# A change to a kernel

A Trainium2 kernel in Tile. Each change is traced through the code before it is run; then its result is given, and at the end why.

## The inputs

From the reference program:

~~~python
D_MODEL = 1024
BATCH = 1
SEQ = 256
DEPTH = 1
D_RNN = 1024
RNN_BLOCKS = 16
RNN_BW = D_RNN // RNN_BLOCKS
CONV_W = 4
LRU_C = 8.0
N_HEADS = 16
N_KV = 4
HEAD_DIM = 64
GROUP = N_HEADS // N_KV
WINDOW = 128
BLOCK_Q = 128
Q_DIM = N_HEADS * HEAD_DIM
KV_DIM = N_KV * HEAD_DIM
N_EXPERTS = 32
TOP_K = 4
D_FF = 1024
SWIGLU_LIMIT = 7.0
SWIGLU_ALPHA = 1.702
MOE_BLOCK = 128
EPS = 1e-6
SPLITS = (D_RNN, D_RNN, Q_DIM, KV_DIM, KV_DIM, D_MODEL, D_MODEL)
D_IN = sum(SPLITS)
kernel_name = "hybrid_rglru_swa_sink_moe_block"
_drawn_inputs = setup_inputs
def setup_inputs(seed: int = 0) -> dict:
    key = jax.random.key(seed)
    ks = jax.random.split(key, 24)
    f32 = jnp.float32
    L = DEPTH
    def nrm(k, shape, scale):
        return jax.random.normal(k, shape, f32) * scale
    def gain(k, shape):
        return 1.0 + 0.05 * jax.random.normal(k, shape, f32)
    u = jax.random.uniform(ks[12], (L, D_RNN), f32, 0.9, 0.999)
    sig = u ** (1.0 / LRU_C)
    rg_lambda = jnp.log(sig) - jnp.log1p(-sig)
    return {
        "x": nrm(ks[0], (BATCH, SEQ, D_MODEL), 1.0),
        "c": nrm(ks[1], (BATCH, D_MODEL), 1.0),
        "w_ada": nrm(ks[2], (L, D_MODEL, 6 * D_MODEL), 0.5 * D_MODEL ** -0.5),
        "b_ada": nrm(ks[3], (L, 6 * D_MODEL), 0.02),
        "norm_pre_mix": gain(ks[4], (L, D_MODEL)),
        "norm_post_mix": gain(ks[5], (L, D_MODEL)),
        "norm_pre_ffn": gain(ks[6], (L, D_MODEL)),
        "norm_post_ffn": gain(ks[7], (L, D_MODEL)),
        "w_in": nrm(ks[8], (L, D_MODEL, D_IN), D_MODEL ** -0.5),
        "b_in": nrm(ks[9], (L, D_IN), 0.02),
        "conv_w": nrm(ks[10], (L, CONV_W, D_RNN), CONV_W ** -0.5),
        "conv_b": nrm(ks[11], (L, D_RNN), 0.02),
        "rg_w_a": nrm(ks[13], (L, RNN_BLOCKS, RNN_BW, RNN_BW), RNN_BW ** -0.5),
        "rg_b_a": nrm(ks[14], (L, D_RNN), 0.02),
        "rg_w_x": nrm(ks[15], (L, RNN_BLOCKS, RNN_BW, RNN_BW), RNN_BW ** -0.5),
        "rg_b_x": nrm(ks[16], (L, D_RNN), 0.02),
        "rg_lambda": rg_lambda,
        "attn_sinks": nrm(ks[17], (L, N_HEADS), 0.5),
        "w_o_rnn": nrm(ks[18], (L, D_RNN, D_MODEL), D_RNN ** -0.5),
        "w_o_attn": nrm(ks[19], (L, Q_DIM, D_MODEL), Q_DIM ** -0.5),
        "w_out": nrm(ks[20], (L, D_MODEL, D_MODEL), D_MODEL ** -0.5),
        "router_w": nrm(ks[21], (L, D_MODEL, N_EXPERTS), D_MODEL ** -0.5),
        "router_b": nrm(ks[22], (L, N_EXPERTS), 0.01),
        "moe_w1": nrm(jax.random.fold_in(ks[23], 0), (L, N_EXPERTS, D_MODEL, 2 * D_FF), D_MODEL ** -0.5),
        "moe_b1": nrm(jax.random.fold_in(ks[23], 1), (L, N_EXPERTS, 2 * D_FF), 0.02),
        "moe_w2": nrm(jax.random.fold_in(ks[23], 2), (L, N_EXPERTS, D_FF, D_MODEL), D_FF ** -0.5),
        "moe_b2": nrm(jax.random.fold_in(ks[23], 3), (L, N_EXPERTS, D_MODEL), 0.02),
    }
def setup_inputs(seed=0):
    import zlib
    import numpy as np
    out = dict(_drawn_inputs(seed))
    spreads = {}
    factors = {'norm_post_ffn': 4.123,
     'rg_b_a': 8.0,
     'rg_b_x': 8.0,
     'attn_sinks': 4.331,
     'router_b': 3.359,
     'moe_b1': 8.0,
     'moe_b2': 8.0}
    for name, (base, spread) in spreads.items():
        noise = np.random.default_rng([zlib.crc32(name.encode()), seed]).standard_normal(out[name].shape)
        drawn = base * np.exp(spread * noise) if base else spread * noise
        out[name] = __import__('jax').numpy.asarray(drawn.astype(out[name].dtype))
    for name, factor in factors.items():
        out[name] = (out[name] * factor).astype(out[name].dtype)
    return out
~~~

## The kernel

This version passes the check below.

~~~python
import math
from contextlib import ExitStack
import concourse.bass as bass
import concourse.tile as tile
from concourse import mybir
from concourse._compat import with_exitstack
F32 = mybir.dt.float32
I32 = mybir.dt.int32
AF = mybir.ActivationFunctionType
OP = mybir.AluOpType
AX = mybir.AxisListType
ENG = mybir.EngineType
P = 128
D = 1024
S = 256
KC = D // P
NH = 16
E = 32
CAP = 64
NR = S // CAP
EPS = 1e-6
LIMIT = 7.0
ALPHA = 1.702
RING = 15
AGAIN = 6
NEG = -1.0e30
BIG = 3.0e38
VEC = {}
_o = 0
for _n, _w in (("b_ada", 48), ("n_pre_mix", 8), ("n_post_mix", 8), ("n_pre_ffn", 8), ("n_post_ffn", 8),
               ("b_xr", 8), ("b_gr", 8), ("b_q", 8), ("b_k", 2), ("b_ga_r", 8), ("b_ga_a", 8),
               ("cw0", 8), ("cw1", 8), ("cw2", 8), ("cw3", 8), ("cb", 8), ("rba", 8), ("rbx", 8), ("lam", 8)):
    VEC[_n] = (_o, _w)
    _o += _w
NVEC = _o
ROWS = {"v": (0, 256), "sink": (256, 16), "rb": (272, 32)}
NROW = 304
@with_exitstack
def tile_hybrid_block(ctx: ExitStack, tc: tile.TileContext, x_in, xT, c, vecs, rows, w_ada, w_g1, w_qk, w_v, w_gate,
                      w_bd, w_or, w_oa, w_o, w_router, w1, b1, w2, b2, out):
    nc = tc.nc
    consts = ctx.enter_context(tc.tile_pool(name="consts", bufs=1))
    big = ctx.enter_context(tc.tile_pool(name="big", bufs=1))
    ring = ctx.enter_context(tc.tile_pool(name="ring", bufs=RING))
    sm = ctx.enter_context(tc.tile_pool(name="sm", bufs=2))
    psum = ctx.enter_context(tc.tile_pool(name="psum", bufs=1, space=bass.MemoryType.PSUM))
    before_experts = ExitStack()
    tmp = before_experts.enter_context(tc.tile_pool(name="tmp", bufs=12))
    ctx.enter_context(tc.manual_schedule())
    def wtile(src, shape, queue=nc.sync):
        t = ring.tile([P] + list(shape), F32, name="w", tag="w")
        queue.dma_start(out=t, in_=src)
        return t
    def rtile(shape, name):
        return ring.tile([P] + list(shape), F32, name=name, tag="w")
    def t2(shape=(512,), parts=P, name="t2"):
        return tmp.tile([parts] + list(shape), F32, name=name, tag="t2")
    def bank(tag, shape=(512,), parts=P):
        return psum.tile([parts] + list(shape), F32, name="bank_" + tag, tag=tag, bufs={"p": 3, "a": 5}[tag])
    cb = rtile((D,), "cb")
    nc.sync.dma_start(out=cb, in_=bass.AP(tensor=c.tensor, offset=c.offset, ap=[[0, P], [1, D]]))
    wada = [ring.tile([P, 2, D], F32, name="w", tag="w")]
    for n in range(2):
        nc.sync.dma_start(out=wada[0][:, n], in_=w_ada[0, :, n])
    vec = consts.tile([P, NVEC], F32, name="vec")
    nc.scalar.dma_start(out=vec, in_=vecs)
    x = big.tile([P, 2, D], F32, name="x", tag="x")
    for t in range(2):
        nc.sync.dma_start(out=x[:, t], in_=x_in[:, t])
    def v(name, j=None):
        o, w = VEC[name]
        return vec[:, o:o + w] if j is None else vec[:, o + j:o + j + 1]
    eps = consts.tile([P, 1], F32, name="eps")
    nc.vector.memset(eps, EPS)
    sc_ = rtile((D,), "sc_")
    nc.scalar.activation(sc_, cb, AF.Sigmoid)
    warm = consts.tile([P, 1], F32, name="warm")
    nc.scalar.activation(warm, eps, AF.Sqrt)
    nd0 = consts.tile([P, P], F32, name="nd0")
    nc.gpsimd.iota(nd0, pattern=[[1, P]], base=0, channel_multiplier=-1, allow_small_or_imprecise_dtypes=True)
    ident = consts.tile([P, P], F32, name="ident")
    nc.vector.tensor_scalar(ident, nd0, 0.0, None, op0=OP.is_equal)
    ones = consts.tile([P, P], F32, name="ones")
    nc.vector.memset(ones, 1.0)
    before = consts.tile([P, P], F32, name="before")
    nc.vector.tensor_scalar(before, nd0, 0.0, None, op0=OP.is_gt)
    nc.vector.tensor_tensor(sc_, cb, sc_, op=OP.mult)
    ada = consts.tile([P, 48], F32, name="ada")
    def ada_dot(wt, n, j):
        nc.vector.scalar_tensor_tensor(wt[:, n], wt[:, n], 1.0, sc_, op0=OP.mult, op1=OP.mult,
                                       accum_out=ada[:, j:j + 1])
    def rstd(ss, n):
        r = sm.tile([P, 2], F32, name="rs")
        nc.scalar.activation(r[:, :n], ss, AF.Sqrt, bias=eps, scale=1.0 / D)
        nc.vector.reciprocal(r[:, :n], r[:, :n])
        return r
    ssq = consts.tile([P, 2], F32, name="ssq")
    scb = consts.tile([P, KC], F32, name="scb")
    ada_dot(wada[0], 0, 0)
    ada_dot(wada[0], 1, 8)
    junk = rtile((2, D), "junk")
    nc.scalar.activation(junk[:, 0], x[:, 0], AF.Square, accum_out=ssq[:, 0:1])
    nc.vector.scalar_tensor_tensor(junk[:, 1], x[:, 1], 1.0, x[:, 1], op0=OP.mult, op1=OP.mult,
                                   accum_out=ssq[:, 1:2])
    rt = rstd(ssq, 2)
    rb = bank("p", (S,))
    for t in range(2):
        nc.tensor.transpose(rb[:, t * P:(t + 1) * P], rt[:, t:t + 1].to_broadcast([P, P]), ident)
    r1 = t2((S,))
    nc.scalar.activation(r1, rb, AF.Copy)
    o_, _ = VEC["b_ada"]
    nc.vector.tensor_scalar(scb, vec[:, o_ + 8:o_ + 16], 1.0, None, op0=OP.add)
    hT = big.tile([P, KC, S], F32, name="hT", tag="h")
    am = consts.tile([P, KC], F32, name="am")
    xr = big.tile([P, KC, S + 3], F32, name="xr", tag="A")
    nc.vector.memset(xr[:, :, 0:3], 0.0)
    g1b = [bank("p") for _ in range(3)] + [bank("a") for _ in range(5)]
    for k in range(KC):
        nc.sync.dma_start(out=hT[:, k], in_=xT[:, k])
        if k:
            wada.append(wtile(w_ada[k], (2, D)))
            ada_dot(wada[k], 0, k)
            ada_dot(wada[k], 1, 8 + k)
        wt = rtile((2048,), "w")
        for h in range(2):
            nc.sync.dma_start(out=wt[:, h * D:(h + 1) * D], in_=w_g1[k, :, h * D:(h + 1) * D])
        nc.vector.scalar_tensor_tensor(am[:, k:k + 1], ada[:, 8 + k:9 + k], scb[:, k:k + 1], v("n_pre_mix", k),
                                       op0=OP.add, op1=OP.mult)
        nc.vector.scalar_tensor_tensor(hT[:, k], hT[:, k], am[:, k:k + 1], r1, op0=OP.mult, op1=OP.mult)
        nc.vector.tensor_scalar(hT[:, k], hT[:, k], ada[:, k:k + 1], vec[:, o_ + k:o_ + k + 1], op0=OP.add,
                                op1=OP.add)
        for f in range(16):
            nc.tensor.matmul(g1b[f // 2][:, (f % 2) * S:(f % 2 + 1) * S], wt[:, f * P:(f + 1) * P], hT[:, k],
                             start=k == 0 and f % 2 == 0, stop=k == KC - 1, skip_group_check=True)
        if k == 1:
            row = consts.tile([P, NROW], F32, name="row")
            nc.scalar.dma_start(out=row, in_=bass.AP(tensor=rows.tensor, offset=rows.offset, ap=[[0, P], [1, NROW]]))
            rw = consts.tile([P, KC, E], F32, name="rw")
            nc.scalar.dma_start(out=rw, in_=w_router)
            wbd = wtile(w_bd, (2, KC, P), nc.scalar)
    iota = consts.tile([P, S], F32, name="iota")
    nc.gpsimd.iota(iota, pattern=[[1, S]], base=0, channel_multiplier=0, allow_small_or_imprecise_dtypes=True)
    kmq = t2((S,), name="kmq")
    nc.gpsimd.iota(kmq, pattern=[[1, S]], base=-P, channel_multiplier=-1, allow_small_or_imprecise_dtypes=True)
    nc.gpsimd.affine_select(out=nd0, in_=nd0, pattern=[[-1, P]], compare_op=OP.is_ge, fill=NEG, base=0,
                            channel_multiplier=1)
    nd1 = consts.tile([P, S], F32, name="nd1")
    nc.gpsimd.affine_select(out=nd1, in_=kmq, pattern=[[-1, S]], compare_op=OP.is_ge, fill=NEG, base=P,
                            channel_multiplier=1)
    nc.gpsimd.affine_select(out=nd1, in_=nd1, pattern=[[1, S]], compare_op=OP.is_ge, fill=NEG, base=-1,
                            channel_multiplier=-1)
    lt = consts.tile([P, 4, 8], F32, name="lt")
    nc.scalar.activation(lt[:, 0], v("lam"), AF.Abs)
    nc.scalar.activation(lt[:, 0], lt[:, 0], AF.Exp, scale=-1.0)
    nc.vector.tensor_scalar(lt[:, 1], lt[:, 0], 2.0, None, op0=OP.add)
    nc.vector.reciprocal(lt[:, 1], lt[:, 1])
    nc.vector.tensor_tensor(lt[:, 0], lt[:, 0], lt[:, 1], op=OP.mult)
    nc.vector.tensor_tensor(lt[:, 1], lt[:, 0], lt[:, 0], op=OP.mult)
    nc.vector.tensor_scalar(lt[:, 2], lt[:, 1], 1.0 / 17, 1.0 / 15, op0=OP.mult, op1=OP.add)
    for n in (13, 11, 9, 7, 5, 3, 1):
        nc.vector.tensor_tensor(lt[:, 2], lt[:, 2], lt[:, 1], op=OP.mult)
        nc.vector.tensor_scalar(lt[:, 2], lt[:, 2], 1.0 / n, None, op0=OP.add)
    nc.vector.scalar_tensor_tensor(lt[:, 2], lt[:, 2], 2.0, lt[:, 0], op0=OP.mult, op1=OP.mult)
    nc.vector.tensor_scalar(lt[:, 3], v("lam"), -1.0, 0.0, op0=OP.mult, op1=OP.max)
    nc.vector.tensor_tensor(lt[:, 2], lt[:, 2], lt[:, 3], op=OP.add)
    nc.vector.tensor_scalar(lt[:, 3], lt[:, 2], -8.0, None, op0=OP.mult)
    nc.vector.tensor_scalar(lt[:, 0], lt[:, 2], 8.0, None, op0=OP.mult)
    gr = big.tile([P, KC, S], F32, name="gr", tag="gr")
    qT = big.tile([P, KC, S], F32, name="qT", tag="q")
    kT = big.tile([P, 2, S], F32, name="kT", tag="k")
    vv = big.tile([P, 2, S], F32, name="vv", tag="v")
    def mm_pair(wt, rhs):
        b = bank("p", (2, S))
        for n in range(2):
            for k in range(KC):
                nc.tensor.matmul(b[:, n], wt[:, n, k], rhs[:, k], start=k == 0, stop=k == KC - 1)
        return b
    def mm_q(i):
        return mm_pair(wtile(w_qk[i], (2, KC, P)), hT)
    def ev_k(b):
        for n in range(2):
            nc.vector.tensor_scalar(kT[:, n], b[:, n], v("b_k", n), None, op0=OP.add)
    def ev_q(i, b):
        for n in range(2):
            nc.vector.tensor_scalar(qT[:, 2 * i + n], b[:, n], v("b_q", 2 * i + n), 0.125, op0=OP.add, op1=OP.mult)
    def mm_v():
        wt = wtile(w_v, (KC, S))
        b = bank("p", (2, S))
        for t in range(2):
            for k in range(KC):
                nc.tensor.matmul(b[:, t], hT[:, k, t * P:(t + 1) * P], wt[:, k], start=k == 0, stop=k == KC - 1)
        return b
    def ev_v(b):
        nc.vector.tensor_tensor(vv, b, row[:, None, 0:256].to_broadcast([P, 2, S]), op=OP.add)
    mgate = {}
    def mm_gate(i):
        return mm_pair(wtile(w_gate[i], (2, KC, P)), hT)
    def ev_gate(i, b):
        if i % 4 == 0:
            mgate[i // 4] = big.tile([P, KC, S], F32, name="mgate", tag="A" if i >= 4 else "sgr")
        for n in range(2):
            f = 2 * (i % 4) + n
            nc.vector.tensor_scalar(mgate[i // 4][:, f], b[:, n], v("b_ga_a" if i >= 4 else "b_ga_r", f), None,
                                    op0=OP.add)
    late = {}
    def ada_load(j):
        late[j] = wtile(w_ada[j], (2, D))
    def ada_run(j):
        for n in range(2):
            ada_dot(late[j], n, 2 * j + n)
    U = {}
    def conv(u):
        t = rtile((4, 2, S), "rnn")
        U[u] = [t[:, i] for i in range(4)]
        xc = U[u][0]
        for n in range(2):
            f = 2 * u + n
            nc.vector.tensor_scalar(xc[:, n], xr[:, f, 0:S], v("cw0", f), v("cb", f), op0=OP.mult, op1=OP.add)
            for w in range(1, 4):
                nc.vector.scalar_tensor_tensor(xc[:, n], xr[:, f, w:w + S], v(f"cw{w}", f), xc[:, n],
                                               op0=OP.mult, op1=OP.add)
    def rnn_gates(u):
        xc, r_, i_, a_ = U[u]
        ba, bx = bank("a", (2, S)), bank("a", (2, S))
        for n in range(2):
            f = 2 * u + n
            nc.tensor.matmul(ba[:, n], wbd[:, 0, f], xc[:, n], start=True, stop=True)
            nc.tensor.matmul(bx[:, n], wbd[:, 1, f], xc[:, n], start=True, stop=True)
        for n in range(2):
            f = 2 * u + n
            nc.scalar.activation(r_[:, n], ba[:, n], AF.Sigmoid, bias=v("rba", f))
            nc.scalar.activation(i_[:, n], bx[:, n], AF.Sigmoid, bias=v("rbx", f))
        nc.gpsimd.tensor_tensor(i_, xc, i_, op=OP.mult)
    def gelu(u):
        g = gr[:, 2 * u:2 * u + 2]
        z = t2((2, S))
        nc.vector.tensor_tensor(z, g, g, op=OP.mult)
        nc.vector.tensor_scalar(z, z, 0.044715, 1.0, op0=OP.mult, op1=OP.add)
        nc.gpsimd.tensor_tensor(z, z, g, op=OP.mult)
        nc.scalar.activation(z, z, AF.Sigmoid, scale=2.0 * math.sqrt(2.0 / math.pi))
        nc.gpsimd.tensor_tensor(g, z, g, op=OP.mult)
    def decay(u):
        xc, r_, i_, a_ = U[u]
        for n in range(2):
            f = 2 * u + n
            nc.scalar.activation(a_[:, n], r_[:, n], AF.Exp, scale=lt[:, 3, f:f + 1])
            nc.scalar.activation(r_[:, n], r_[:, n], AF.Tanh, scale=lt[:, 0, f:f + 1])
    def decay2(u):
        xc, r_, i_, a_ = U[u]
        z = t2((2, S))
        nc.vector.tensor_tensor(z, a_, a_, op=OP.mult)
        nc.vector.scalar_tensor_tensor(r_, z, 1.0, r_, op0=OP.add, op1=OP.mult)
    def mult_sqrt(u):
        nc.scalar.activation(U[u][1], U[u][1], AF.Sqrt)
    def scan(u):
        xc, r_, i_, a_ = U[u]
        nc.vector.memset(r_[:, :, 0:1], 1.0)
        nc.vector.tensor_tensor(i_, i_, r_, op=OP.mult)
        for n in range(2):
            nc.vector.tensor_tensor_scan(xc[:, n], a_[:, n], i_[:, n], 0.0, op0=OP.mult, op1=OP.add)
        g = gr[:, 2 * u:2 * u + 2]
        nc.vector.tensor_tensor(g, g, xc, op=OP.mult)
    slopes = [2.0 ** (-8.0 * (h + 1) / NH) for h in range(NH)]
    sink = row[:, 256:272]
    STEPS = ((0, (0, 1, 2, 3)), (1, (0, 1)), (1, (2, 3)))
    hold, mxs, nms, ess, dens = {}, {}, {}, {}, {}
    def att_mm(pr, st):
        blk, gs = STEPS[st]
        n = P * (blk + 1)
        bb = [bank("a", (len(gs), n)) for _ in range(2)]
        for i, g in enumerate(gs):
            for half in range(2):
                hs = slice(half * 64, (half + 1) * 64)
                nc.tensor.matmul(bb[half][:, i], qT[hs, pr * 4 + g, blk * P:(blk + 1) * P], kT[hs, pr, 0:n],
                                 start=True, stop=True)
        return bb
    def att_tile(pr, half, blk, g0):
        return hold[pr, half][:, blk + g0 // 2].rearrange("p (g n) -> p g n", n=P * (blk + 1))
    def att_max(pr, st, bb):
        if st == 0:
            for half in range(2):
                hold[pr, half] = rtile((3, 512), "att")
            mxs[pr] = sm.tile([P, 2, 8], F32, name="mx")
        blk, gs = STEPS[st]
        n = P * (blk + 1)
        nd = nd0 if blk == 0 else nd1
        for half in range(2):
            t = att_tile(pr, half, blk, gs[0])
            for i, g in enumerate(gs):
                nc.vector.scalar_tensor_tensor(t[:, i], nd[:, :n], slopes[pr * 8 + half * 4 + g], bb[half][:, i],
                                               op0=OP.mult, op1=OP.add)
            nc.vector.tensor_reduce(mxs[pr][:, blk, half * 4 + gs[0]:half * 4 + gs[0] + len(gs)], t, axis=AX.X,
                                    op=OP.max)
        if st == 2:
            skp = sink[:, None, pr * 8:pr * 8 + 8].to_broadcast([P, 2, 8])
            nms[pr], ess[pr], dens[pr] = [sm.tile([P, 2, 8], F32, name=n_) for n_ in ("nm", "es", "den")]
            nc.vector.tensor_tensor(mxs[pr], mxs[pr], skp, op=OP.max)
            nc.vector.tensor_scalar(nms[pr], mxs[pr], -1.0, None, op0=OP.mult)
            nc.vector.tensor_tensor(ess[pr], nms[pr], skp, op=OP.add)
    def att_exp(pr):
        nc.scalar.activation(ess[pr], ess[pr], AF.Exp)
        for half in range(2):
            for blk, gs in STEPS:
                t = att_tile(pr, half, blk, gs[0])
                for i, g in enumerate(gs):
                    h = half * 4 + g
                    nc.scalar.activation(t[:, i], t[:, i], AF.Exp, bias=nms[pr][:, blk, h:h + 1],
                                         accum_out=dens[pr][:, blk, h:h + 1])
    def att_norm(pr):
        den = dens[pr]
        nc.vector.tensor_tensor(den, den, ess[pr], op=OP.add)
        nc.vector.reciprocal(den, den)
        for blk, gs in STEPS:
            for half in range(2):
                t = att_tile(pr, half, blk, gs[0])
                h = half * 4 + gs[0]
                nc.gpsimd.tensor_tensor(t, t, den[:, blk, h:h + len(gs), None].to_broadcast(list(t.shape)), op=OP.mult)
    def att_turn(pr, blk):
        pTs = {}
        for kb in range(blk + 1):
            for half in range(2):
                b = bank("a", (4, P))
                for g in range(4):
                    t = att_tile(pr, half, blk, 0 if blk == 0 else g // 2 * 2)
                    gi = g if blk == 0 else g % 2
                    nc.tensor.transpose(b[:, g], t[:, gi, kb * P:(kb + 1) * P], ident)
                pT = pTs[kb, half] = t2((4, P))
                if half == 0:
                    nc.scalar.activation(pT, b, AF.Copy)
                else:
                    nc.vector.tensor_copy(pT, b)
        return pTs
    def att_apply(pr, blk, pTs):
        o = bank("a", (4, P))
        for kb in range(blk + 1):
            for half in range(2):
                kv = pr * 2 + half
                nc.tensor.matmul(o[half * 64:(half + 1) * 64], vv[:, kb, kv * 64:(kv + 1) * 64], pTs[kb, half],
                                 start=kb == 0, stop=kb == blk)
        nc.scalar.activation(qT[:, pr * 4:pr * 4 + 4, blk * P:(blk + 1) * P], o, AF.Copy)
    bk = mm_q(0)
    for f in range(8):
        b_ = g1b[f // 2][:, (f % 2) * S:(f % 2 + 1) * S]
        nc.scalar.activation(xr[:, f, 3:], b_, AF.Identity, bias=v("b_xr", f))
        b_ = g1b[4 + f // 2][:, (f % 2) * S:(f % 2 + 1) * S]
        nc.vector.tensor_scalar(gr[:, f], b_, v("b_gr", f), None, op0=OP.add)
    conv(0)
    ev_k(bk)
    b0 = mm_q(1)
    rnn_gates(0)
    conv(1)
    ev_q(0, b0)
    b0 = mm_q(2)
    rnn_gates(1)
    conv(2)
    ev_q(1, b0)
    b0 = mm_q(3)
    rnn_gates(2)
    conv(3)
    gelu(0)
    ev_q(2, b0)
    s0 = att_mm(0, 0)
    b0 = mm_q(4)
    rnn_gates(3)
    att_max(0, 0, s0)
    gelu(1)
    ev_q(3, b0)
    s0 = att_mm(0, 1)
    b0 = mm_v()
    att_max(0, 1, s0)
    gelu(2)
    gelu(3)
    ev_v(b0)
    s0 = att_mm(0, 2)
    ada_load(8)
    b0 = mm_gate(0)
    att_max(0, 2, s0)
    att_exp(0)
    s0 = att_mm(1, 0)
    ada_run(8)
    ev_gate(0, b0)
    ada_load(9)
    b0 = mm_gate(1)
    att_max(1, 0, s0)
    for u in range(4):
        decay(u)
    s0 = att_mm(1, 1)
    ada_run(9)
    ev_gate(1, b0)
    ada_load(10)
    b0 = mm_gate(2)
    att_norm(0)
    att_max(1, 1, s0)
    s0 = att_mm(1, 2)
    ada_run(10)
    ev_gate(2, b0)
    ada_load(11)
    b0 = mm_gate(3)
    att_max(1, 2, s0)
    decay2(0)
    decay2(1)
    ev_gate(3, b0)
    att_exp(1)
    p00 = att_turn(0, 0)
    b0 = mm_gate(4)
    decay2(2)
    decay2(3)
    for u in range(4):
        mult_sqrt(u)
    att_apply(0, 0, p00)
    ev_gate(4, b0)
    att_norm(1)
    p01 = att_turn(0, 1)
    b0 = mm_gate(5)
    ada_run(11)
    scan(0)
    ada_load(12)
    att_apply(0, 1, p01)
    ev_gate(5, b0)
    p10 = att_turn(1, 0)
    ada_load(13)
    b0 = mm_gate(6)
    scan(1)
    scan(2)
    att_apply(1, 0, p10)
    ev_gate(6, b0)
    p11 = att_turn(1, 1)
    ada_load(14)
    b0 = mm_gate(7)
    scan(3)
    ada_run(12)
    att_apply(1, 1, p11)
    ev_gate(7, b0)
    for m_ in mgate.values():
        for i in range(2):
            nc.scalar.activation(m_[:, 4 * i:4 * i + 4], m_[:, 4 * i:4 * i + 4], AF.Sigmoid)
    mg = big.tile([P, KC, S], F32, name="mg", tag="h")
    todo = list(range(13, 24))
    nxt = 15
    for i in range(4):
        m = mg[:, 2 * i:2 * i + 2]
        t = t2((2, S))
        br = mm_pair(wtile(w_or[i], (2, KC, P)), gr)
        for _ in range(2):
            if nxt < 24:
                ada_load(nxt)
                nxt += 1
        ba = mm_pair(wtile(w_oa[i], (2, KC, P)), qT)
        if nxt < 24:
            ada_load(nxt)
            nxt += 1
        for _ in range(2 if i else 1):
            ada_run(todo.pop(0))
        nc.vector.tensor_tensor(m, mgate[0][:, 2 * i:2 * i + 2], br, op=OP.mult)
        ada_run(todo.pop(0))
        nc.vector.tensor_tensor(t, mgate[1][:, 2 * i:2 * i + 2], ba, op=OP.mult)
        nc.gpsimd.tensor_tensor(m, m, t, op=OP.add)
    wo = [wtile(w_o[i], (2, D)) for i in range(4)]
    gm = consts.tile([P, KC], F32, name="gm")
    a2 = consts.tile([P, KC], F32, name="a2")
    gf = consts.tile([P, KC], F32, name="gf")
    nc.vector.tensor_tensor(ada[:, 16:48], ada[:, 16:48], vec[:, o_ + 16:o_ + 48], op=OP.add)
    nc.vector.tensor_tensor(gm, ada[:, 16:24], v("n_post_mix"), op=OP.mult)
    nc.vector.scalar_tensor_tensor(a2, ada[:, 32:40], 1.0, v("n_pre_ffn"), op0=OP.add, op1=OP.mult)
    nc.vector.tensor_tensor(gf, ada[:, 40:48], v("n_post_ffn"), op=OP.mult)
    def spread(dst, col):
        for i in range(2):
            b = bank("p")
            for n in range(4):
                k = 4 * i + n
                nc.tensor.transpose(b[:, n * P:(n + 1) * P], col[:, k:k + 1].to_broadcast([P, P]), ident)
            nc.scalar.activation(dst(i), b, AF.Copy)
    rws = big.tile([P, 2, D], F32, name="rws", tag="gr")
    sh2 = ada[:, 24:32]
    b2s = [big.tile([E, 512], F32, name="b2s", tag=tag) for tag in ("k", "v")]
    for i in range(2):
        nc.scalar.dma_start(out=b2s[i], in_=b2[:, i * 512:(i + 1) * 512])
    b1s = consts.tile([P, 512], F32, name="b1s")
    nc.scalar.dma_start(out=b1s, in_=b1)
    ht = big.tile([P, 2, D], F32, name="ht", tag="q")
    h2T = big.tile([P, 2, KC, P], F32, name="h2T", tag="A")
    lg = consts.tile([P, 2, E + 4], F32, name="lg")
    nc.gpsimd.memset(lg[:, :, E:], -BIG)
    top = consts.tile([P, 2, 8], F32, name="top")
    mk = consts.tile([P, 2, E + 4], F32, name="mk")
    nv = consts.tile([P, 2], F32, name="nv")
    gate = consts.tile([P, 2, E], F32, name="gate")
    mask = consts.tile([P, 2, E], F32, name="mask")
    pos = consts.tile([P, 2, E], F32, name="pos")
    den_g = consts.tile([P, 2], F32, name="den_g")
    sums = consts.tile([P, 2, 4], F32, name="sums")
    part = consts.tile([P, 2, 2], F32, name="part")
    cnt = consts.tile([1, E], I32, name="cnt")
    mixb = {(t, h): bank("a") for t in (1, 0) for h in range(2)}
    def halves(h):
        return slice(h * 512, (h + 1) * 512)
    def w_out(t, h, ks=range(KC)):
        for k in ks:
            nc.tensor.matmul(mixb[t, h], mg[:, k, t * P:(t + 1) * P], wo[k // 2][:, k % 2, halves(h)],
                             start=k == 0, stop=k == KC - 1)
        if ks[-1] == KC - 1:
            square(mixb[t, h], t, h)
    def square(src, t, i):
        j = t2()
        nc.scalar.activation(j, src, AF.Square, accum_out=sums[:, t, i:i + 1])
        if i % 2 == 0:
            nc.vector.tensor_scalar(part[:, t, i // 2:i // 2 + 1], sums[:, t, i:i + 1], 1.0 / D, EPS, op0=OP.mult,
                                    op1=OP.add)
    def rstd2(t, i):
        r = sm.tile([P, 1], F32, name="rs2")
        nc.scalar.activation(r, sums[:, t, i + 1:i + 2], AF.Sqrt, bias=part[:, t, i // 2:i // 2 + 1], scale=1.0 / D)
        nc.vector.reciprocal(r, r)
        return r
    def residual(t):
        r = rstd2(t, 0)
        for h in range(2):
            m = t2()
            nc.vector.scalar_tensor_tensor(m, mixb[t, h], r, rws[:, 0, halves(h)], op0=OP.mult, op1=OP.mult)
            nc.vector.tensor_tensor(x[:, t, halves(h)], x[:, t, halves(h)], m, op=OP.add)
            square(x[:, t, halves(h)], t, 2 + h)
    def norm2(t):
        r = rstd2(t, 2)
        for h in range(2):
            s = halves(h)
            nc.vector.scalar_tensor_tensor(ht[:, t, s], x[:, t, s], r, rws[:, 1, s], op0=OP.mult, op1=OP.mult)
    def turn_h2(t, h):
        b = bank("p", (4, P))
        for n in range(4):
            nc.tensor.transpose(b[:, n], ht[:, t, (4 * h + n) * P:(4 * h + n + 1) * P], ident)
        nc.vector.tensor_tensor(h2T[:, t, 4 * h:4 * h + 4], b, sh2[:, 4 * h:4 * h + 4, None].to_broadcast([P, 4, P]),
                                op=OP.add)
    def logits(t, h, lb):
        for k in range(4 * h, 4 * h + 4):
            nc.tensor.matmul(lb, h2T[:, t, k], rw[:, k], start=k == 0, stop=k == KC - 1)
    def choose(t, lb):
        nc.vector.tensor_tensor(lg[:, t, :E], lb, row[:, 272:304], op=OP.add)
        nc.vector.max(out=top[:, t], in_=lg[:, t, :E])
        nc.vector.tensor_scalar(nv[:, t:t + 1], top[:, t, 0:1], -1.0, None, op0=OP.mult)
        nc.vector.memset(top[:, t, 4:8], -BIG)
        nc.vector.match_replace(out=mk[:, t], in_to_replace=top[:, t], in_values=lg[:, t], imm_value=BIG)
        nc.vector.tensor_scalar(mask[:, t], mk[:, t, :E], 1.0e38, None, op0=OP.is_ge)
    def number(t):
        pb = bank("p", (E,))
        nc.tensor.matmul(pb, before, mask[:, t], start=True, stop=t == 0)
        if t:
            nc.tensor.matmul(pb, ones, mask[:, 0], start=False, stop=True)
        nc.vector.scalar_tensor_tensor(pos[:, t], pb, 1.0, mask[:, t], op0=OP.add, op1=OP.mult)
        nc.vector.tensor_scalar(pos[:, t], pos[:, t], -1.0, None, op0=OP.add)
    def weigh():
        for t in range(2):
            nc.scalar.activation(gate[:, t], lg[:, t, :E], AF.Exp, bias=nv[:, t:t + 1])
        for t in range(2):
            nc.vector.scalar_tensor_tensor(gate[:, t], gate[:, t], 1.0, mask[:, t], op0=OP.mult, op1=OP.mult,
                                           accum_out=den_g[:, t:t + 1])
        nc.vector.reciprocal(den_g, den_g)
        for t in range(2):
            nc.vector.tensor_scalar(gate[:, t], gate[:, t], den_g[:, t:t + 1], None, op0=OP.mult)
    xgs = {}
    def slots(b, t, out):
        nc.vector.tensor_tensor(out, iota[:, None, 0:CAP].to_broadcast([P, 4, CAP]),
                                pos[:, t, 4 * b:4 * b + 4, None].to_broadcast([P, 4, CAP]), op=OP.is_equal)
    def gather(b, i, ts=range(2), ps=None):
        if b not in xgs:
            pms = t3("pm", (2, 4, CAP))
            for t in range(2):
                slots(b, t, pms[:, t])
            xgs[b] = (big.tile([P, KC, 4, CAP], F32, name="xg", tag="A" if b % 2 else "gr"), pms)
        xg, pms = xgs[b]
        if ps is None:
            ps = bank("p", (2, 4 * CAP))
        for n in range(2):
            f = 2 * i + n
            for t in ts:
                nc.tensor.matmul(ps[:, n], ht[:, t, f * P:(f + 1) * P], pms[:, t].rearrange("p a b -> p (a b)"),
                                 start=t == 0 and n == 0 if len(ts) == 1 else t == 0, stop=t == 1,
                                 skip_group_check=len(ts) == 1)
        if ts[-1] == 1:
            for n in range(2):
                f = 2 * i + n
                nc.scalar.activation(xg[:, f].rearrange("p e s -> p (e s)"), ps[:, n], AF.Identity, bias=sh2[:, f:f + 1])
        return ps
    w_out(0, 0)
    spread(lambda i: rws[:, 0, halves(i)], gm)
    w_out(0, 1, range(0, 4))
    spread(lambda i: rws[:, 1, halves(i)], a2)
    nc.scalar.activation(warm, eps, AF.Sqrt)
    w_out(0, 1, range(4, 8))
    residual(0)
    norm2(0)
    w_out(1, 0)
    turn_h2(0, 0)
    turn_h2(0, 1)
    w_out(1, 1, range(0, 2))
    lb0 = bank("p", (E,))
    logits(0, 0, lb0)
    logits(0, 1, lb0)
    choose(0, lb0)
    w_out(1, 1, range(2, 6))
    number(0)
    order = [(E // 2 + i) % E for i in range(E)]
    b0 = order[0] // 4
    pm0 = t2((2, 4, CAP))
    slots(b0, 0, pm0[:, 0])
    w_out(1, 1, range(6, 8))
    residual(1)
    xgs[b0] = (None, pm0)
    pss = [gather(b0, i, (0,), bank("a", (2, 4 * CAP))) for i in range(4)]
    norm2(1)
    turn_h2(1, 0)
    turn_h2(1, 1)
    lb1 = bank("p", (E,))
    logits(1, 0, lb1)
    logits(1, 1, lb1)
    choose(1, lb1)
    number(1)
    slots(b0, 1, pm0[:, 1])
    nb = bank("p", (E,), 1)
    for t in range(2):
        nc.tensor.matmul(nb, ones[:, 0:1], mask[:, t], start=t == 0, stop=t == 1)
    nc.vector.tensor_copy(cnt, nb)
    xgs[b0] = (big.tile([P, KC, 4, CAP], F32, name="xg", tag="A" if b0 % 2 else "gr"), pm0)
    before_experts.close()
    tmp2 = ctx.enter_context(tc.tile_pool(name="tmp2", bufs=1))
    tagged = {"pg": 2, "G": 2, "pm1": 2}
    def t3(tag, shape=(512,)):
        return tmp2.tile([P] + list(shape), F32, name=tag, tag=tag, bufs=tagged.get(tag, 1))
    def gather1(e, r):
        pms = []
        for t in range(2):
            pm = t3("pm1", (CAP,))
            nc.vector.tensor_scalar(pm, iota[:, r * CAP:(r + 1) * CAP], pos[:, t, e:e + 1], None, op0=OP.is_equal)
            pms.append(pm)
        ps = bank("p")
        for t in range(2):
            for h in range(2):
                nc.tensor.matmul(ps[h * 64:(h + 1) * 64], pms[t], ht[:, t, halves(h)], start=t == 0, stop=t == 1)
        xs = t3("ys")
        nc.scalar.activation(xs, ps, AF.Copy)
        xg = t3("xg1", (4, 2, 64))
        nc.vector.tensor_tensor(xg, turned(xs).rearrange("p j (h s) -> p j h s", h=2),
                                sh2.rearrange("p (h j) -> p j h", h=2)[:, :, :, None].to_broadcast([P, 4, 2, 64]),
                                op=OP.add)
        return xg
    def first(e, xk, w1t, ks=range(KC), bb=None):
        bb = bb or (bank("a"), bank("a"))
        for k in ks:
            for i, o in enumerate(bb):
                for h in range(2):
                    c0 = i * D + h * 512
                    nc.tensor.matmul(o[h * 64:(h + 1) * 64], xk(k), w1t[k][:, c0:c0 + 512], start=k == 0, stop=False)
        if ks[-1] == KC - 1:
            for i, o in enumerate(bb):
                for h in range(2):
                    c0 = 4 * e + 2 * i + h
                    nc.tensor.matmul(o[h * 64:(h + 1) * 64], ident[:, c0:c0 + 1].to_broadcast([P, CAP]), b1s,
                                     start=False, stop=True)
        return bb
    def swiglu(bb, more=""):
        g, l = bb
        gl, s, li = t3("gl"), t3("s"), t3("li" + more)
        nc.vector.tensor_scalar(gl, g, LIMIT, None, op0=OP.min)
        nc.scalar.activation(s, gl, AF.Sigmoid, scale=ALPHA)
        nc.vector.tensor_scalar(li, l, LIMIT, -LIMIT, op0=OP.min, op1=OP.max)
        nc.vector.scalar_tensor_tensor(li, li, 1.0, gl, op0=OP.add, op1=OP.mult)
        nc.vector.tensor_tensor(li, li, s, op=OP.mult)
        return li
    def turned(li):
        ps = bank("p", (4, P))
        for j in range(4):
            nc.tensor.transpose(ps[:, j], li[:, j * P:(j + 1) * P], ident)
        return ps
    def turn(li, aT):
        nc.scalar.activation(aT, turned(li), AF.Copy)
    def marks(e, r):
        pg = t3("pg1" if r else "pg", (2, 2, CAP))
        for t in range(2):
            nc.vector.tensor_scalar(pg[:, t], iota[:, None, r * CAP:(r + 1) * CAP].to_broadcast([P, 2, CAP]),
                                    pos[:, t, e:e + 1], gate[:, t, e:e + 1], op0=OP.is_equal, op1=OP.mult)
        return pg
    def spots(pg, tag="G"):
        ps = bank("p", (2, P))
        for t in range(2):
            nc.tensor.transpose(ps[:, t], pg[:, t].rearrange("p a b -> p (a b)"), ident)
        G = t3(tag, (S,))
        nc.scalar.activation(G, ps.rearrange("p a b -> p (a b)"), AF.Copy)
        return G
    def second(aT, w2t):
        y = bank("a")
        for k in range(KC):
            lhs = aT[:, k % 4, (k // 4) * 64:(k // 4 + 1) * 64]
            for h in range(2):
                nc.tensor.matmul(y[h * 64:(h + 1) * 64], lhs, w2t[k // 2][:, k % 2, halves(h)],
                                 start=k == 0, stop=k == KC - 1)
        ys = t3("ys")
        nc.scalar.activation(ys, y, AF.Copy)
        return ys
    def combine(G, ys):
        for t in range(2):
            bb = [bank("p") for _ in range(2)]
            for h in range(2):
                nc.tensor.matmul(bb[h], G[h * 64:(h + 1) * 64, t * P:(t + 1) * P], ys[h * 64:(h + 1) * 64],
                                 start=True, stop=True)
            for h in range(2):
                d = ff[:, t, halves(h)]
                nc.vector.tensor_tensor(d, d, bb[h], op=OP.add)
    def gates_turned():
        ps = bank("p", (S,), E)
        for t in range(2):
            nc.tensor.transpose(ps[:, t * P:(t + 1) * P], gate[:, t], ident)
        gT = t3("G", (S,))
        nc.vector.tensor_copy(gT[:E], ps)
        return gT
    def bias2(gT):
        for t in range(2):
            for h in range(2):
                b = bank("p")
                nc.tensor.matmul(b, gT[:E, t * P:(t + 1) * P], b2s[h], start=True, stop=True)
                nc.scalar.activation(ff[:, t, halves(h)], b, AF.Copy)
    engines = [ENG.PE, ENG.Activation, ENG.DVE]
    def more(n, r, body):
        with tc.If(n > r * CAP):
            body(r)
            if r + 1 < NR:
                more(n, r + 1, body)
    def w1_load(e, queue=nc.sync, spaces=()):
        ts = []
        for k in range(KC):
            if k < KC - len(spaces):
                ts.append(wtile(w1[e, k], (2 * D,), queue))
            else:
                t = big.tile([P, 2 * D], F32, name="w", tag=spaces[k - KC])
                queue.dma_start(out=t, in_=w1[e, k])
                ts.append(t)
        return ts
    def w2_load(e, queue=nc.sync):
        return [wtile(w2[e, k], (2, D), queue) for k in range(4)]
    def first_more(e, r, w1t):
        if r == 1:
            spare[:] = [bank("a"), bank("a")]
        x1 = gather1(e, r)
        first(e, lambda k: x1[:, k % 4, k // 4], w1t, bb=spare)
        turn(swiglu(spare, "1"), held[e % 2, r])
    def second_more(e, r, w2t):
        G = spots(marks(e, r), "G1")
        combine(G, second(held[e % 2, r], w2t))
    held, act, num, w1ts, w2ts, spare = {}, {}, {}, {}, {}, []
    e = order[0]
    w1ts[e] = w1_load(e)
    bb = None
    xk = lambda e: lambda k: xgs[e // 4][0][:, k, e % 4]
    gather(b0, 0, (1,), pss[0])
    gather(b0, 1, (1,), pss[1])
    bb = first(e, xk(e), w1ts[e], range(0, 2))
    gather(b0, 2, (1,), pss[2])
    bb = first(e, xk(e), w1ts[e], range(2, 4), bb)
    gather(b0, 3, (1,), pss[3])
    bb = first(e, xk(e), w1ts[e], range(4, 8), bb)
    weigh()
    act[e] = swiglu(bb)
    for n in range(1, E + 1):
        p_ = order[n - 1]
        if n == 1:
            gT = gates_turned()
        pg = marks(p_, 0)
        if n < E:
            e = order[n]
            w1ts[e] = w1_load(e, spaces=("sgr", "h", "A") if n == 1 else ())
            bb = first(e, xk(e), w1ts[e])
            if n >= AGAIN:
                num[e] = nc.values_load(cnt[:, e:e + 1], engines=engines, min_val=0, max_val=S,
                                        skip_runtime_bounds_check_because="a count of the tokens")
                more(num[e], 1, lambda r: first_more(e, r, w1ts[e]))
        w2ts[p_] = w2_load(p_)
        aT = t3("aT", (4, P))
        turn(act[p_], aT)
        G = spots(pg)
        if n < E:
            act[e] = swiglu(bb)
        if n == 1:
            ff = big.tile([P, 2, D], F32, name="ff", tag="h")
            bias2(gT)
            ht4 = big.tile([P, 4, 4, P], F32, name="held", tag="sgr")
            held.update({(0, r): big.tile([P, 4, P], F32, name="held", tag="kv"[r - 1]) for r in (1, 2)})
            held.update({pr: ht4[:, i] for i, pr in enumerate(((0, 3), (1, 1), (1, 2), (1, 3)))})
        ys = second(aT, w2ts[p_])
        if n < E - 4:
            for i in (0, 1) if n == 1 else (n % 4,):
                gather(order[n - n % 4 + 4] // 4, i)
        combine(G, ys)
        if n > AGAIN:
            more(num[p_], 1, lambda r: second_more(p_, r, w2ts[p_]))
    for e in order[:AGAIN]:
        again = nc.values_load(cnt[:, e:e + 1], engines=engines + [ENG.SP], min_val=0, max_val=S,
                               skip_runtime_bounds_check_because="a count of the tokens")
        with tc.If(again > CAP):
            w1t, w2t = w1_load(e, nc.scalar), w2_load(e, nc.scalar)
            def rest(r):
                first_more(e, r, w1t)
                second_more(e, r, w2t)
            rest(1)
            more(again, 2, rest)
    gfr = [t3("li1"), t3("xg1")]
    spread(lambda i: gfr[i], gf)
    for t in range(2):
        for h in range(2):
            j = t3("gl" if h else "s")
            nc.scalar.activation(j, ff[:, t, halves(h)], AF.Square, accum_out=sums[:, t, h:h + 1])
        nc.vector.tensor_scalar(part[:, t, 0:1], sums[:, t, 0:1], 1.0 / D, EPS, op0=OP.mult, op1=OP.add)
        r = rstd2(t, 0)
        for h in range(2):
            s = halves(h)
            o = t3("aT" if h else "ys")
            nc.vector.scalar_tensor_tensor(o, ff[:, t, s], r, gfr[h], op0=OP.mult, op1=OP.mult)
            nc.vector.tensor_tensor(o, o, x[:, t, s], op=OP.add)
            nc.sync.dma_start(out=out[t * P:(t + 1) * P, s], in_=o)
def kernel(**inputs):
    import numpy as np
    import concourse.bacc as bacc
    from concourse.bass_utils import run_bass_kernel_spmd
    a = {k: np.asarray(z)[0] if k != "c" else np.asarray(z) for k, z in inputs.items()}
    def cols(z):
        return z.reshape(-1, P).T
    heads = []
    for pr in range(2):
        for g in range(4):
            heads += [8 * pr + g, 8 * pr + 4 + g]
    perm = np.concatenate([np.arange(h * 64, h * 64 + 64) for h in heads])
    w_in, b_in = a["w_in"], a["b_in"]
    cut = np.cumsum([0, D, D, D, 256, 256, D, D])
    wi = [w_in[:, cut[i]:cut[i + 1]] for i in range(7)]
    bi = [b_in[cut[i]:cut[i + 1]] for i in range(7)]
    wi[2], bi[2] = wi[2][:, perm], bi[2][perm]
    def pairs(w):
        n = w.shape[1] // 256
        return w.reshape(KC, P, n, 2, P).transpose(2, 1, 3, 0, 4)
    ada_order = [j for k in range(8) for j in (k, 8 + k)] + list(range(16, 48))
    w_ada = a["w_ada"].T.reshape(48, P, D)[ada_order].reshape(24, 2, P, D).transpose(0, 2, 1, 3)
    vecs = np.concatenate([cols(z) for z in (
        a["b_ada"], a["norm_pre_mix"], a["norm_post_mix"], a["norm_pre_ffn"], a["norm_post_ffn"],
        bi[0], bi[1], bi[2], bi[3], bi[5], bi[6], a["conv_w"][0], a["conv_w"][1], a["conv_w"][2], a["conv_w"][3],
        a["conv_b"], a["rg_b_a"], a["rg_b_x"], a["rg_lambda"])], axis=1)
    rows = np.concatenate([bi[4], a["attn_sinks"], a["router_b"]])[None]
    bd = np.zeros((P, 2, KC, P), np.float32)
    for i, nme in enumerate(("rg_w_a", "rg_w_x")):
        z = a[nme]
        for j in range(16):
            s = (j % 2) * 64
            bd[s:s + 64, i, j // 2, s:s + 64] = z[j]
    apart = lambda z: np.concatenate([z[..., 0::2], z[..., 1::2]], axis=-1)
    arrays = {
        "x": a["x"].reshape(2, P, D).transpose(1, 0, 2),
        "xT": a["x"].T.reshape(KC, P, S).transpose(1, 0, 2),
        "c": a["c"],
        "vecs": vecs,
        "rows": rows,
        "w_ada": w_ada,
        "w_g1": np.concatenate([wi[0], wi[1]], axis=1).reshape(KC, P, 2048),
        "w_qk": np.concatenate([pairs(wi[3]), pairs(wi[2])], axis=0),
        "w_v": wi[4].reshape(KC, P, S).transpose(1, 0, 2),
        "w_gate": np.concatenate([pairs(wi[5]), pairs(wi[6])], axis=0),
        "w_bd": bd,
        "w_or": pairs(a["w_o_rnn"]),
        "w_oa": pairs(a["w_o_attn"][perm]),
        "w_o": a["w_out"].reshape(4, 2, P, D).transpose(0, 2, 1, 3),
        "w_router": a["router_w"].reshape(KC, P, E).transpose(1, 0, 2),
        "w1": apart(a["moe_w1"]).reshape(E, KC, P, 2 * D),
        "b1": apart(a["moe_b1"]).reshape(4 * E, 512),
        "w2": a["moe_w2"].reshape(E, 4, 2, P, D).transpose(0, 1, 3, 2, 4),
        "b2": a["moe_b2"],
    }
    arrays = {f"in_{k}_dram": np.ascontiguousarray(z) for k, z in arrays.items()}
    nc = bacc.Bacc("TRN2", target_bir_lowering=False, num_devices=1)
    args = [nc.dram_tensor(k, z.shape, F32, kind="ExternalInput").ap() for k, z in arrays.items()]
    args.append(nc.dram_tensor("out_0_dram", (S, D), F32, kind="ExternalOutput").ap())
    with tile.TileContext(nc) as tc:
        tile_hybrid_block(tc, *args)
    r = run_bass_kernel_spmd(nc, [arrays], core_ids=[0])
    return r.results[0]["out_0_dram"][None]
~~~

## The check

Each version is built for the chip and then run in the instruction-level simulator with its race detector on. The run must end, and the outputs must be finite and agree with the reference within bounds. A version can fail by a data race, a semaphore race, a deadlock, NaN or inf, wrong values, a read of memory that it has not written, or a refusal by the build. The simulator fills memory that was never written with NaN and refuses most reads of bytes that still belong to an earlier tile. Tile gives a tile its slot at its first write; tiles of one tag take their slots in the order in which the code first writes them, while other ready work may be reordered; a deadlock over slots is found when the kernel is built.

## Change 1, to the kernel above

~~~diff
--- before.py
+++ after.py
@@ -70,11 +70,11 @@
     def v(name, j=None):
         o, w = VEC[name]
         return vec[:, o:o + w] if j is None else vec[:, o + j:o + j + 1]
-    eps = consts.tile([P, 1], F32, name="eps")
+    eps_warm = consts.tile([P, 2], F32, name="eps")
+    eps, warm = eps_warm[:, 0:1], eps_warm[:, 1:2]
     nc.vector.memset(eps, EPS)
     sc_ = rtile((D,), "sc_")
     nc.scalar.activation(sc_, cb, AF.Sigmoid)
-    warm = consts.tile([P, 1], F32, name="warm")
     nc.scalar.activation(warm, eps, AF.Sqrt)
     nd0 = consts.tile([P, P], F32, name="nd0")
     nc.gpsimd.iota(nd0, pattern=[[1, P]], base=0, channel_multiplier=-1, allow_small_or_imprecise_dtypes=True)
@@ -684,14 +684,16 @@
         G = t3(tag, (S,))
         nc.scalar.activation(G, ps.rearrange("p a b -> p (a b)"), AF.Copy)
         return G
-    def second(aT, w2t):
-        y = bank("a")
-        for k in range(KC):
+    def second(aT, w2t, ks=range(KC), y=None, tag="ys"):
+        y = y or bank("a")
+        for k in ks:
             lhs = aT[:, k % 4, (k // 4) * 64:(k // 4 + 1) * 64]
             for h in range(2):
                 nc.tensor.matmul(y[h * 64:(h + 1) * 64], lhs, w2t[k // 2][:, k % 2, halves(h)],
                                  start=k == 0, stop=k == KC - 1)
-        ys = t3("ys")
+        if ks[-1] < KC - 1:
+            return y
+        ys = t3(tag)
         nc.scalar.activation(ys, y, AF.Copy)
         return ys
     def combine(G, ys):
@@ -782,37 +784,60 @@
             ht4 = big.tile([P, 4, 4, P], F32, name="held", tag="sgr")
             held.update({(0, r): big.tile([P, 4, P], F32, name="held", tag="kv"[r - 1]) for r in (1, 2)})
             held.update({pr: ht4[:, i] for i, pr in enumerate(((0, 3), (1, 1), (1, 2), (1, 3)))})
-        ys = second(aT, w2ts[p_])
+        if n == E:
+            break
+        if n - 1 >= AGAIN:
+            more(num[p_], 1, lambda r: second_more(p_, r, w2ts[p_]))
+        ys = second(aT, w2ts[p_], tag="ys" if n < E - 1 else "pm")
         if n < E - 4:
             for i in (0, 1) if n == 1 else (n % 4,):
                 gather(order[n - n % 4 + 4] // 4, i)
-        combine(G, ys)
-        if n > AGAIN:
-            more(num[p_], 1, lambda r: second_more(p_, r, w2ts[p_]))
-    for e in order[:AGAIN]:
-        again = nc.values_load(cnt[:, e:e + 1], engines=engines + [ENG.SP], min_val=0, max_val=S,
-                               skip_runtime_bounds_check_because="a count of the tokens")
-        with tc.If(again > CAP):
-            w1t, w2t = w1_load(e, nc.scalar), w2_load(e, nc.scalar)
-            def rest(r):
-                first_more(e, r, w1t)
-                second_more(e, r, w2t)
-            rest(1)
-            more(again, 2, rest)
-    gfr = [t3("li1"), t3("xg1")]
-    spread(lambda i: gfr[i], gf)
+        if n < E - 1:
+            combine(G, ys)
+        else:
+            before_last = G, ys
+    gfr = rtile((2, 512), "gfr")
+    spread(lambda i: gfr[:, i], gf)
+    nc.scalar.activation(warm, eps, AF.Sqrt)
+    low = min(order[:AGAIN])
+    most = consts.tile([1, 1], I32, name="most")
+    nc.vector.tensor_reduce(most, cnt[:, low:low + AGAIN], axis=AX.X, op=OP.max)
+    every = engines + [ENG.SP]
+    some = nc.values_load(most, engines=every, min_val=0, max_val=S,
+                          skip_runtime_bounds_check_because="a count of the tokens")
+    with tc.If(some > CAP):
+        for e in order[:AGAIN]:
+            again = nc.values_load(cnt[:, e:e + 1], engines=every, min_val=0, max_val=S,
+                                   skip_runtime_bounds_check_because="a count of the tokens")
+            with tc.If(again > CAP):
+                w1t, w2t = w1_load(e, nc.scalar), w2_load(e, nc.scalar)
+                def rest(r):
+                    first_more(e, r, w1t)
+                    second_more(e, r, w2t)
+                rest(1)
+                more(again, 2, rest)
+    more(num[p_], 1, lambda r: second_more(p_, r, w2ts[p_]))
+    y = second(aT, w2ts[p_], range(0, 2))
+    combine(*before_last)
+    y = second(aT, w2ts[p_], range(2, 4), y)
+    ys = second(aT, w2ts[p_], range(4, 8), y, "li1")
+    os = {(t, h): t3(tag) for (t, h), tag in zip(((0, 0), (0, 1), (1, 0), (1, 1)), ("ys", "xg1", "aT", "li"))}
+    combine(G, ys)
     for t in range(2):
         for h in range(2):
             j = t3("gl" if h else "s")
             nc.scalar.activation(j, ff[:, t, halves(h)], AF.Square, accum_out=sums[:, t, h:h + 1])
+    for t, h in ((0, 0), (0, 1), (1, 0)):
+        nc.gpsimd.tensor_tensor(os[t, h], ff[:, t, halves(h)], gfr[:, h], op=OP.mult)
+    for t in range(2):
         nc.vector.tensor_scalar(part[:, t, 0:1], sums[:, t, 0:1], 1.0 / D, EPS, op0=OP.mult, op1=OP.add)
         r = rstd2(t, 0)
+        if t:
+            nc.vector.tensor_tensor(os[1, 1], ff[:, 1, halves(1)], gfr[:, 1], op=OP.mult)
         for h in range(2):
-            s = halves(h)
-            o = t3("aT" if h else "ys")
-            nc.vector.scalar_tensor_tensor(o, ff[:, t, s], r, gfr[h], op0=OP.mult, op1=OP.mult)
-            nc.vector.tensor_tensor(o, o, x[:, t, s], op=OP.add)
-            nc.sync.dma_start(out=out[t * P:(t + 1) * P, s], in_=o)
+            o = os[t, h]
+            nc.vector.scalar_tensor_tensor(o, o, r, x[:, t, halves(h)], op0=OP.mult, op1=OP.add)
+            (nc.sync if h else nc.scalar).dma_start(out=out[t * P:(t + 1) * P, halves(h)], in_=o)
 def kernel(**inputs):
     import numpy as np
     import concourse.bacc as bacc
~~~

### Trace

**Step 1. The hunks.**
- Hunk 1: `eps` and `warm` become columns 0 and 1 of one `[P, 2]` tile in `consts`.
- Hunk 2: `second` gains `ks`, `y` and `tag`. It can return the open bank (tag "a") after part of the k range, and its result can go to a chosen tag of `tmp2`.
- Hunk 3, loop: `break` at n == 32. `second_more` for the previous expert moves before `second`. At n == 31 the result goes to tag "pm" and its `combine` is postponed.
- Hunk 3, after the loop: `gfr` moves from "li1"/"xg1" to one tile of the ring (tag "w"). There is a new `most` (I32 [1,1]) and a new outer `If`. The last expert's `second_more`, `second` and `combine` now come after the block for the first six experts. The output tiles take "ys", "xg1", "aT", "li"; three products run on GpSimd; the output DMAs are split between sync and scalar.

**Step 2. `eps_warm`.** Is `eps` written before it is read? `nc.vector.memset(eps, EPS)` fills column 0, and `nc.scalar.activation(warm, eps, AF.Sqrt)` reads column 0 and writes column 1. `rstd` reads only `eps`. Nothing reads `warm`. Both columns start on a 4-byte boundary. The memset line closes it.

**Step 3. The moved `second_more` inside the loop.** At n = 7, p_ = order[6] = 22, and `n - 1 >= AGAIN` is 6 >= 6, the same condition as n > 6. `num[22]` was set at n = 6. `held[0, r]` for 22 was written at n = 6, while iteration 7 writes `held[1, r]` for expert 23, so parity keeps them apart. Tags used are "pg1", "G1" and "ys"; the main `ys` is first written only afterwards, so the single "ys" slot is free for each in turn. Addition into `ff` is only reordered.

**Step 4. Tag "pm" at n = 31.** Who still holds "pm" there? Gathers run while n < 28. At n = 27 the call is `gather(order[28] // 4, 3)`, the last read of its `pms`. The slot is free at n = 31. The shape (512,) has the same size as (2, 4, 64). This holds.

**Step 5. Names kept past the loop.** At n = 32, p_ = order[31] = 15. Before `break`, the code writes `pg`, `w2ts[15] = w2_load(15)`, `aT` and `G = spots(pg)`. "G" has two buffers: the G of n = 31 (in `before_last`) and the G of n = 32. Code inside the `If` uses "G1", so neither is displaced. "aT" stays with expert 15 until the last `second`; the new "aT" user is `os[1, 0]`, first written after that. The delayed `ys` sits in "pm", so "ys" is free for `gather1` and `second_more`.

**Step 6. Ring slots across the delayed block.** `w2ts[15]` and `gfr` now outlive the block of the first six experts; do the slots still suffice? RING = 15 and no hunk alters it. All of these share tag "w":
- `w2_load` makes `[wtile(w2[e, k], (2, D), queue) for k in range(4)]`, so `w2ts[15]` has 4 tiles, filled at n = 32. Their reads are `second(aT, w2ts[p_], ...)` over k 0..7, which touches `w2t[0]` to `w2t[3]`, plus `second_more(p_, ...)`. Every read is written after `with tc.If(some > CAP)`.
- `gfr = rtile((2, 512), "gfr")` has 1 tile, written by `spread` before the `If` and read in the closing products after it.

That is 5 slots taken on entry. Within the block, e = 16:
- `w1_load(e, nc.scalar)` with empty `spaces` makes 8 tiles: 13 taken.
- `w2_load(e, nc.scalar)` makes 4 tiles: tile 0 is the 14th and tile 1 the 15th. Tile 2 would be the 16th, tile 3 the 17th.

Can anything return a slot before tile 2 is written? The eight w1 tiles are read by `first_more` in `rest(1)`, and again in `more(again, 2, rest)`, all written after the loads. w2 tiles 0 and 1 are read later still. `w2ts[15]` and `gfr` are read only after the whole block. `w1ts[15]` is already finished with at n = 31, so it neither holds nor supplies anything beyond the 15 counted.

So the write of the third w2 tile needs a release that comes only from instructions behind it in code order. Under `manual_schedule`, and with tiles of one tag first written in code order, no reordering removes the wait. In the earlier version `w2ts[15]` was finished before this block and `gfr` was in `tmp2`, leaving 12 of 15. The new count is 17 of 15. This is a cycle over slots, found whatever the run-time token counts are, because the `If` body is built in any case.

**Step 7. `held` across the block.** `second_more(15, r)` reads `held[1, r]`, written at n = 31. The block in between writes `held[1, r]` for 17, 19 and 21. If expert 15 and one of those both exceed 64 tokens, expert 15 would be added with the other's activations. That depends on the counts, and the mean is 32, so it is only a possible fault of values, and it comes after the build.

**Step 8. The remaining operands.** `most` reduces `cnt[:, 16:22]` along X with max; low = 16 covers order[:6] = 16..21, and counts up to 256 are exact in fp32. `nc.gpsimd.tensor_tensor` reads `ff` and `gfr` in SBUF; the Trainium skill rules out only PSUM for GpSimd, and no operand is there. `os[1, 1]` is written on VectorE before its read. The y bank gets `start` at k = 0 and `stop` at k = 7; the `combine` between uses banks of tag "p", so the open group is not disturbed. `y or bank("a")` depends on a tile's truth value, which the printed lines do not settle.

**Step 9. Weighing.** The count in step 6 is certain on every schedule and independent of data. The overwritten `held` is met only at run time, for particular counts. The forecast is that scheduling stops with a slot deadlock on tag "w", at the third w2 tile in the re-run block.

Verdict before the run: it deadlocks (chance of passing: 4 in 100).

### Result

The version deadlocked.

~~~text
DeadlockException: Deadlock detected!
Tile w_14118 (needed by I-14110, BassTileConditionalBlock from kernel.py::808) is waiting for a slot of tag 'w' (without tag= or offset=, a tile's tag is its name) of pool 'ring' (bufs=15); only 5 of that tag's slots are held (by gfr_14088, w_14068, w_14070, w_14072, w_14074), but this control-flow block can't start until as many are free as its body uses.
If the tiles on a line above must be live at the same time, raise bufs= for their tag or give some of them another tag.
  line 900, in kernel: with tile.TileContext(nc) as tc:
~~~

## Trying a fix

Step 6 found this: the block's body needs at least 12 slots of tag `w`, while `gfr_14088` and `w_14068` to `w_14074` hold 5 of 15. A repair must leave at most three held and cap the body at 12; step 7's `held` overwrite needs mending too.

~~~diff
--- before.py
+++ after.py
@@ -735,6 +735,11 @@
                 ts.append(t)
         return ts
-    def w2_load(e, queue=nc.sync):
-        return [wtile(w2[e, k], (2, D), queue) for k in range(4)]
+    def w2_load(e, queue=nc.sync, spaces=()):
+        ts = [wtile(w2[e, k], (2, D), queue) for k in range(4 - len(spaces))]
+        for tag in spaces:
+            t = big.tile([P, 2, D], F32, name="w", tag=tag)
+            queue.dma_start(out=t, in_=w2[e, len(ts)])
+            ts.append(t)
+        return ts
     def first_more(e, r, w1t):
         if r == 1:
@@ -742,8 +747,8 @@
         x1 = gather1(e, r)
         first(e, lambda k: x1[:, k % 4, k // 4], w1t, bb=spare)
-        turn(swiglu(spare, "1"), held[e % 2, r])
+        turn(swiglu(spare, "1"), held[e % 2 if e in num else 0, r])
     def second_more(e, r, w2t):
         G = spots(marks(e, r), "G1")
-        combine(G, second(held[e % 2, r], w2t))
+        combine(G, second(held[e % 2 if e in num else 0, r], w2t))
     held, act, num, w1ts, w2ts, spare = {}, {}, {}, {}, {}, []
     e = order[0]
@@ -773,5 +778,5 @@
                                         skip_runtime_bounds_check_because="a count of the tokens")
                 more(num[e], 1, lambda r: first_more(e, r, w1ts[e]))
-        w2ts[p_] = w2_load(p_)
+        w2ts[p_] = w2_load(p_, spaces=("gr", "A") if n == E else ())
         aT = t3("aT", (4, P))
         turn(act[p_], aT)
@@ -807,9 +812,14 @@
                           skip_runtime_bounds_check_because="a count of the tokens")
     with tc.If(some > CAP):
+        w1t = [rtile((2 * D,), "w") for _ in range(KC)]
+        w2t = [rtile((2, D), "w") for _ in range(4)]
         for e in order[:AGAIN]:
             again = nc.values_load(cnt[:, e:e + 1], engines=every, min_val=0, max_val=S,
                                    skip_runtime_bounds_check_because="a count of the tokens")
             with tc.If(again > CAP):
-                w1t, w2t = w1_load(e, nc.scalar), w2_load(e, nc.scalar)
+                for k in range(KC):
+                    nc.scalar.dma_start(out=w1t[k], in_=w1[e, k])
+                for k in range(4):
+                    nc.scalar.dma_start(out=w2t[k], in_=w2[e, k])
                 def rest(r):
                     first_more(e, r, w1t)
~~~

Two `w2ts[15]` tiles move to `gr` and `A`, whose last readers precede them, so two ring tiles and `gfr` remain: 3 + 12 = 15. The block refills twelve tiles for all six experts, and uses only `held[0, r]`, which expert 14 has finished with. The fit is exact, without a spare slot. The remaining risk is tiles first written in one inner `If` and rewritten in the next, though `held` already crosses blocks so. Chance of passing: 76 in 100.

The patched version passed the check.

The run confirms that the block can now start and the outputs agree (not run on a chip). It cures the fault, giving up every spare slot of tag `w`. "must leave at most three held and cap the body at 12" is too narrow: a body of ten tiles would fit beside five held. Neither the refilled tiles nor the `held[0, r]` mend, which acts only on certain counts, was tested alone.

## Why change 1 failed

The deciding rule comes from the message: a control-flow block "can't start until as many are free as its body uses". Under `manual_schedule`, slots released only by code behind the block, on an engine that is listed there and that the block uses, cannot help it start.

In the passing kernel, the last expert's w2 tiles were finished before these lines and `gfr` lay in "li1" and "xg1", so the ring was free for the body.

On a chip. The build stops while the instructions are being ordered, so no program exists and nothing reaches a chip.

The trace in hindsight. The forecast of a deadlock on tag "w" was right, decided by the count in step 6. Step 6 puts the wait at "the write of the third w2 tile", and step 9 repeats "at the third w2 tile in the re-run block". The message shows instead that the outer block itself cannot start. Step 8's doubt over `y or bank("a")` is settled for the check: the patched version keeps it and passes. Step 7's possible fault of values is real in the code of the failing version, but the build stopped before it. In the patched version the first six experts use `held[0, r]`, so `held[1, r]` stays with expert 15.

To carry over. When tiles that its body does not use stay held across an `If`, add their slots, for each tag, to as many as the block's body uses. By the message, for a tag with such tiles held, that sum must fit `bufs` before the block can start.
